# A change to a kernel

A Trainium2 kernel in Tile. Each change is traced through the code before it is run; then its result is given, and at the end why.

## The inputs

From the reference program:

~~~python
D_MODEL = 1024
BATCH = 1
SEQ = 256
DEPTH = 2
DEC_BATCH = 8
DEC_SEQ = 1
PAST_LEN = 1024
PAGE_SIZE = 128
HEAD_DIM = 64
ATT_WIDTH = D_MODEL // 2
N_HEADS = ATT_WIDTH // HEAD_DIM
N_KV = 2
HG = N_HEADS // N_KV
CMP_BLOCK = 32
CMP_STRIDE = 16
CMP_HID = 128
SLC_BLOCK = 64
N_SEL = 16
WINDOW = 512
Q_BLOCK = 128
FORCE_BONUS = 1e6
SSM_INNER = D_MODEL - ATT_WIDTH
SSM_HEAD_DIM = 64
SSM_HEADS = SSM_INNER // SSM_HEAD_DIM
SSM_GROUPS = 2
D_STATE = 64
SSM_CONV = 4
SSM_CHUNK = 128
CONV_DIM = SSM_INNER + 2 * SSM_GROUPS * D_STATE
D_FF = 2816
FFN_CONV = 3
IN_DIM = ATT_WIDTH + 6 * N_KV * HEAD_DIM + 3 * N_HEADS + SSM_INNER + CONV_DIM + SSM_HEADS
EPS = 1e-6
NEG = -1e30
BIG_POS = 2 ** 30
SCALE = HEAD_DIM ** -0.5
kernel_name = 'nsa_mamba2_hymba_convffn_decode_step'
_first_inputs = setup_inputs
_narrow_inputs = setup_inputs
~~~

The reference program's inputs, by name, type and shape:

~~~text
x_prompt: float32 [1, 256, 1024]
x_sample: float32 [8, 1, 1024]
cache_cmp_k: float32 [2, 80, 128, 2, 64]
cache_cmp_v: float32 [2, 80, 128, 2, 64]
cache_slc_k: float32 [2, 80, 128, 2, 64]
cache_slc_v: float32 [2, 80, 128, 2, 64]
state_win_k: float32 [2, 8, 512, 2, 64]
state_win_v: float32 [2, 8, 512, 2, 64]
state_ssm: float32 [2, 8, 8, 64, 64]
state_ssm_conv: float32 [2, 8, 3, 768]
state_ffn_conv: float32 [2, 8, 2, 2816]
page_table: int32 [8, 8]
c_prompt: float32 [1, 1024]
c_sample: float32 [8, 1024]
ada_w: float32 [2, 1024, 6144]
ada_b: float32 [2, 6144]
norm1_g: float32 [2, 1024]
norm2_g: float32 [2, 1024]
w_in: float32 [2, 1024, 2592]
cmpk_w1: float32 [2, 32, 64, 128]
cmpk_b1: float32 [2, 128]
cmpk_w2: float32 [2, 128, 64]
cmpv_w1: float32 [2, 32, 64, 128]
cmpv_b1: float32 [2, 128]
cmpv_w2: float32 [2, 128, 64]
ssm_conv_w: float32 [2, 4, 768]
ssm_conv_b: float32 [2, 768]
dt_bias: float32 [2, 8]
a_log: float32 [2, 8]
d_skip: float32 [2, 8]
ssm_norm_g: float32 [2, 512]
w_out: float32 [2, 1024, 1024]
ffn_w_up: float32 [2, 1024, 5632]
ffn_conv_w: float32 [2, 3, 2816]
ffn_conv_b: float32 [2, 2816]
ffn_w_down: float32 [2, 2816, 1024]
final_g: float32 [1024]
~~~

## The kernel

This version passes the check below. Parts that the changes do not touch are left out, as marked.

~~~python
from contextlib import ExitStack
import numpy as np
import concourse.bass as bass
import concourse.tile as tile
from concourse import mybir
from concourse._compat import with_exitstack
F32 = mybir.dt.float32
F32R = mybir.dt.float32r
I32 = mybir.dt.int32
AF = mybir.ActivationFunctionType
OP = mybir.AluOpType
AX = mybir.AxisListType
ET = mybir.EngineType
NL = 2
D = 1024
TP = 256
NS = 8
T = TP + NS
KC = 8
NFF = 22
PAST = 1024
NPG = 8
NPOOL = 80
NCMP = 63
EPS = 1e-6
TINY = 1.1754943508222875e-38
GELU_C = 0.7978845608028654
CONST_W = {}
from itertools import chain
ADA_BUFS = {"cmp": 3, "att": 2, "ffn": 4}
def _const_array():
    parts = []
    def add(name, a):
        a = np.asarray(a, np.float32)
        b = np.zeros((128, a.shape[1]), np.float32)
        b[:a.shape[0]] = a
        CONST_W[name] = (sum(x.shape[1] for x in parts), b.shape[1])
        parts.append(b)
    i = np.arange(128)
    slopes = 2.0 ** -(np.arange(8) + 1.0)
    r = i
    c4, rr = r // 32, r % 32
    live = rr < 16
    sp, h = rr // 8, rr % 8
    g = h // 4
    smp = 2 * c4 + sp
    slope = np.where(live, slopes[h], 0.0)
    add("ident", np.eye(128))
# ... lines 49 to 52 left out
    same = (smp[:, None] == smp[None, :]) & (g[:, None] == g[None, :]) & live[:, None] & live[None, :]
    add("two", np.eye(2).reshape(1, 4).repeat(128, 0))
    add("same", same)
    q, k = i[:, None], i[None, :]
# ... lines 57 to 76 left out
    add("gmask", gm)
    add("rmask", np.stack([live & (sp == s) for s in range(2)], 1))
    sel = np.zeros((8, 128))
    sel[smp[live], i[live]] = 1.0
# ... lines 81 to 83 left out
    add("sum4", np.tile(np.eye(32), (4, 1)))
    add("iota", np.broadcast_to(np.arange(16.0), (128, 16)))
    return np.concatenate(parts, 1)
CONSTS = _const_array()
@with_exitstack
def decode_step(ctx, tc, I, O):
    nc = tc.nc
    pinned = set()
    class Pinned:
        def __init__(self, name, engine):
            self.name, self.engine = name, engine
        def __getattr__(self, op):
            f = getattr(self.engine, op)
            def emit(*a, **k):
                ins = f(*a, **k)
                if self.name in pinned:
                    tc.keep_in_program_order(ins)
                return ins
            return emit
    V, S, G, PE = [Pinned(*z) for z in (("DVE", nc.vector), ("ACT", nc.scalar), ("POOL", nc.gpsimd), ("PE", nc.tensor))]
    P = ctx.enter_context(tc.tile_pool(name="sb", bufs=1))
    PS = ctx.enter_context(tc.tile_pool(name="ps", bufs=1, space=bass.MemoryType.PSUM))
    uid = [0]
    pools = [P]
    pools_names = ["sb"]
    def begin(name):
        c = tc.tile_pool(name=name, bufs=1, reuse_waits="tile")
        pools.append(c.__enter__())
        pools_names.append(name)
        return c
    def end(c):
        pools.pop()
        pools_names.pop()
        c.__exit__(None, None, None)
    def sb(shape, tag, bufs=1, dt=F32, pool=None):
        uid[0] += 1
        return (pool or P).tile([128] + list(shape), dt, tag=tag, bufs=bufs, name=f"{tag}_{uid[0]}")
    def ps(tag, bufs):
        uid[0] += 1
        return PS.tile([128, 512], F32, tag=tag, bufs=bufs, name=f"ps{tag}_{uid[0]}")
    def at():
        return ps("at", BANKS[0])
    def mm():
        return ps("mm", BANKS[1])
    def sx():
        return ps("at", BANKS[0])
    def fl():
        return ps("fl", 1)
    def s1(n=288):
        return sb([n], "s1", 6)
    def ph(shape, tag, bufs=1, dt=F32):
        return sb(shape, tag, bufs, dt, pools[-1])
    def small(shape, bufs=1, tag=None):
        return sb(shape, tag, bufs, F32, pools[-1])
    load = Pinned("SP", nc.sync).dma_start
    store = nc.gpsimd.dma_start
    cst = sb([CONSTS.shape[1]], "cst")
    K = {n: cst[:, o:o + w] for n, (o, w) in CONST_W.items()}
    ident, ones = K["ident"], K["one"].to_broadcast([128, 128])
    pt = P.tile([1, NS * NPG], I32, name="pt", tag="pt")
    load(pt, I["pt"])
    cT = s1()[:, :256].rearrange("p (a b) -> p a b", a=KC)
    load(cT, I["cT"])
    x = sb([KC, T], "x")
    th = s1()[:, :256].rearrange("p (a b) -> p a b", a=KC)
# ... lines 149 to 154 left out
    def split(src, hi, lo):
        S.activation(hi, src, AF.Copy)
        V.tensor_tensor(lo, src, hi.bitcast(F32), op=OP.subtract)
    def wsplit(src):
        hi = sb([KC, 128], "whi", WB[0], F32R)
        lo = sb([KC, 128], "wlo", WB[1], F32R)
        split(src, hi, lo)
        return hi, lo
    def gemm8(out, w, a, a0=0, first=True, last=True, n=KC):
        whi, wlo = w
        ahi, alo = a
        for k in range(n):
            PE.matmul(out, whi[:, k, :], ahi[:, a0 + k, :], start=first and k == 0, stop=False)
            PE.matmul(out, whi[:, k, :], alo[:, a0 + k, :], start=False, stop=False)
            PE.matmul(out, wlo[:, k, :], ahi[:, a0 + k, :], start=False, stop=last and k == n - 1)
    def together(calls):
        for n, (out, w, a, start, stop) in enumerate(calls):
            if n == 0:
                PE.matmul(out, w, a, start=start, stop=stop)
                continue
            with tc.high_priority():
                tc.keep_in_program_order(PE.matmul(out, w, a, start=start, stop=stop))
    def rsqrt(m, y, t, ti):
        V.tensor_scalar(ti.bitcast(I32), m.bitcast(I32), 1, None, op0=OP.logical_shift_right)
        V.tensor_scalar(y.bitcast(I32), ti.bitcast(I32), -1.0, float(0x5F3759DF), op0=OP.mult, op1=OP.add)
        for _ in range(3):
            V.tensor_tensor(t, y, y, op=OP.mult)
            V.scalar_tensor_tensor(t, t, -0.5, m, op0=OP.mult, op1=OP.mult)
            V.scalar_tensor_tensor(y, t, 1.5, y, op0=OP.add, op1=OP.mult)
    rows = sb([384], "row")
    G.memset(rows, 1.0)
    def inv_roots(acc, n, scale):
# ... lines 187 to 194 left out
        for i in range(n):
            o = mm()[:, :T]
            for c in range(3):
                w = min(128, T - 128 * c)
                PE.matmul(o[:, 128 * c:128 * c + w], y[:w, n * c + i:n * c + i + 1].to_broadcast([w, 128]), ident[:w, :w],
                          start=True, stop=True)
            out.append(o)
        return out
    SUMS = []
    def square(k):
        sq = s1()[:, :T]
        S.activation(sq, x[:, k, :], AF.Square)
        if k == 0:
            SUMS.append(rows[:, :T])
            G.tensor_copy(SUMS[-1], sq)
        elif k < KC - 1:
            G.tensor_tensor(SUMS[-1], SUMS[-1], sq, op=OP.add)
        else:
            acc = at()[:1, :T]
            PE.matmul(acc, K["one"], SUMS[-1], start=True, stop=False)
            PE.matmul(acc, K["one"], sq, start=False, stop=True)
            SUMS[-1] = acc
    def norm(a, sh, hi, lo):
        rs, = inv_roots(SUMS[-1], 1, 1.0 / D)
        ts = sb([KC, NS], "ts", 1)
        V.tensor_tensor(ts, x[:, :, TP:], a[:, :, 1:9], op=OP.mult)
        V.tensor_tensor(ts, ts, rs[:, TP:].unsqueeze(1).to_broadcast([128, KC, NS]), op=OP.mult)
        V.tensor_tensor(ts, ts, sh[:, :, 1:9], op=OP.add)
        S.activation(hi[:, :, TP:], ts, AF.Copy)
        V.tensor_tensor(lo[:, :, TP:], ts, hi[:, :, TP:].bitcast(F32), op=OP.subtract)
        for k in range(KC):
            t = s1()[:, :TP]
            V.scalar_tensor_tensor(t, x[:, k, :TP], a[:, k, 0:1], rs[:, :TP], op0=OP.mult, op1=OP.mult)
            S.activation(hi[:, k, :TP], t, AF.Identity, bias=sh[:, k, 0:1])
            V.scalar_tensor_tensor(lo[:, k, :TP], t, sh[:, k, 0:1], hi[:, k, :TP].bitcast(F32), op0=OP.add,
                                   op1=OP.subtract)
    def residual(m, out, gate):
        V.scalar_tensor_tensor(x[:, m, :TP], out[:, :TP], gate[:, m, 0:1], x[:, m, :TP], op0=OP.mult, op1=OP.add)
        t = sb([NS], "rt", 2)
        V.tensor_tensor(t, out[:, TP:T], gate[:, m, 1:9], op=OP.mult)
        V.tensor_tensor(x[:, m, TP:], x[:, m, TP:], t, op=OP.add)
    def wtile(src):
        t = sb([KC, 128], "st", WB[2])
        load(t, src)
        return t
    def load_pages(dst, src, s, a0, n, p0=0, pn=NPG):
        _, ids = nc.values_load_multi_w_load_instructions(
            pt[0:1, s * NPG + p0:s * NPG + p0 + pn], engines=[ET.SP], min_val=0, max_val=NPOOL - 1,
            skip_runtime_bounds_check_because="page ids of the pool")
        for i, v in enumerate(ids):
            load(dst[:, i], src[bass.ds(v, 1), :, a0:a0 + n, :].rearrange("o p a f -> (o p) a f"))
    MOD = {}
    def run(gen):
        for _ in gen:
            pass
    def ada(l, js):
        if l not in MOD:
            MOD[l] = sb([48, 9], "mod", 2)
            b = sb([48], "adab", 2)
            load(b, I["adab"][l])
            MOD[l, "b"] = b
        for j in js:
            acc = fl()[:, :256]
            for kk in range(0, KC, 2):
                two = []
                for k in (kk, kk + 1):
                    name = pools_names[-1]
                    t = sb([4, 256], "ada", ADA_BUFS[name[:3]], F32, pools[-2] if name == "attn1" else pools[-1])
                    load(t, I["ada"][l, j, k])
                    two.append((k, t))
                together([(acc[32 * g:32 * g + 32, :], cs[:, k, :], t[:, g, :], k == 1, k == KC - 2)
                          for k, t in reversed(two) for g in range(4)])
                yield
            m = sb([256], "adam", 1)
            S.activation(m, acc, AF.Copy)
            tr = fl()
            for i in range(2):
                PE.transpose(tr[:, i * 128:(i + 1) * 128], m[:, i * 128:(i + 1) * 128], ident)
            V.tensor_tensor(MOD[l][:, 8 * j:8 * j + 8, :].rearrange("p (g i) m -> p g i m", g=4),
                            tr[:, :256].rearrange("p (i g m) -> p g i m", i=2, g=4)[:, :, :, 0:9],
                            MOD[l, "b"][:, 8 * j:8 * j + 8].rearrange("p (g i) -> p g i", g=4)
                            .unsqueeze(3).to_broadcast([128, 4, 2, 9]), op=OP.add)
    def gain(l, j, ng):
        a = sb([KC, 9], "gain", 2)
        V.scalar_tensor_tensor(a, MOD[l][:, 8 * j:8 * j + 8, :], 1.0, ng.unsqueeze(2).to_broadcast([128, KC, 9]),
                               op0=OP.add, op1=OP.mult)
        return a
    PAR = {}
    def params(l):
        w = I["par"].shape[2]
        t = sb([w], "par", 2)
        load(t, I["par"][l])
        o = 0
        p = {}
        for name, shape in PAR_SHAPES:
            n = int(np.prod(shape))
            v = t[:, o:o + n]
            o += n
            p[name] = v if len(shape) == 1 else v.rearrange(
                {2: "p (a b) -> p a b", 3: "p (a b c) -> p a b c"}[len(shape)],
                **dict(zip("ab", shape[:-1])))
        h = sb([6 * 5 + NFF * 4], "halfw", 2)
        V.tensor_scalar(h[:, :30], t[:, PAR_OFF["convw"]:PAR_OFF["convw"] + 30], 0.5, None, op0=OP.mult)
        V.tensor_scalar(h[:, 30:], t[:, PAR_OFF["ffnw"]:PAR_OFF["ffnw"] + NFF * 4], 0.5, None, op0=OP.mult)
        p["convh"] = h[:, :30].rearrange("p (a b) -> p a b", a=6)
        p["ffnh"] = h[:, 30:].rearrange("p (a b) -> p a b", a=NFF)
        w2 = sb([2, 64], "w2h", 2)
        V.tensor_scalar(w2, p["cw2"], 0.5, None, op0=OP.mult)
        p["w2h"] = w2
        PAR[l] = p
    def gelu2(u, n):
        for a in range(0, n, 252):
            b = min(n, a + 252)
            t = s1()[:, :b - a]
            S.activation(t, u[:, a:b], AF.Square)
            V.tensor_scalar(t, t, 0.044715, 1.0, op0=OP.mult, op1=OP.add)
            V.tensor_tensor(t, t, u[:, a:b], op=OP.mult)
            S.activation(t, t, AF.Tanh, scale=GELU_C)
            V.scalar_tensor_tensor(u[:, a:b], t, 1.0, u[:, a:b], op0=OP.add, op1=OP.mult)
    CMP = {}
    def compress(l, both, bufs):
# ... lines 316 to 319 left out
        W = {}
        def weights(kv):
            whi = ph([16, 128], f"cwh{kv * both}", 1, F32R)
            wlo = ph([16, 128], f"cwl{kv * both}", 1, F32R)
            for ab in range(2):
                split(wtile(I["cw1"][l, kv, :, 8 * ab:8 * ab + 8, :]), whi[:, 8 * ab:8 * ab + 8, :],
                      wlo[:, 8 * ab:8 * ab + 8, :])
            W[kv] = (whi, wlo)
        def pages(s, kv, n):
            t = ph([NPG, 2 if both else 1, 128], "cpg", bufs)
            load_pages(t[:, :, :n], I["cmpc"][l], s, kv, n)
            return t
        def unit(kv, sp, raws):
            whi, wlo = W[kv]
            acc = ps("o", 1)
            o = acc[:, :252].rearrange("p (s n) -> p s n", s=2)
            first = True
            for jh in range(2):
                chi = sb([4, 2, 128], "whi", WB[0], F32R)
                clo = sb([4, 2, 128], "wlo", WB[1], F32R)
                for s in range(2):
                    src = raws[s].rearrange("p a (j m) -> p j a m", j=8)[:, jh * 4:jh * 4 + 4]
                    dhi, dlo = [z[:, :, s, :].rearrange("p j (q m) -> p j q m", q=NPG) for z in (chi, clo)]
                    S.activation(dhi, src, AF.Copy)
                    V.tensor_tensor(dlo, src, dhi.bitcast(F32), op=OP.subtract)
                for j in range(4):
                    for ab in range(2):
                        jj = ab * 8 + jh * 4 + j
                        a0 = 2 * ab
                        for w, d in ((whi, chi), (whi, clo), (wlo, chi)):
                            PE.matmul(o, w[:, jj, :], d[:, j, :, a0:a0 + 126], start=first,
                                      stop=(jh == 1 and j == 3 and ab == 1 and w is wlo))
                            first = False
            hid = ph([2, 126], "hid", 2)
            S.activation(hid, o, AF.Identity, bias=p["cb1"][:, kv:kv + 1])
            gelu2(hid.rearrange("p s n -> p (s n)"), 252)
            return kv, sp, hid
        def second(kv, sp, hid):
            hv = hid.rearrange("p s (n g) -> p g s n", g=2)
            o = sx()
            if kv == 0:
                for g in range(2):
                    PE.matmul(o[64 * g:64 * g + 64, :126].rearrange("p (s n) -> p s n", s=2), p["w2h"][:, 0, :],
                              hv[:, g], start=True, stop=True)
                S.activation(kc[:, 2 * sp:2 * sp + 2, :], o[:, :126].rearrange("p (s n) -> p s n", s=2), AF.Copy)
                return
            for s in range(2):
                for g in range(2):
                    PE.matmul(o[:NCMP, s * 128 + g * 64:s * 128 + g * 64 + 64], hv[:, g, s], p["w2h"][:, 1, :],
                              start=True, stop=True)
            S.activation(vc[:NCMP, 2 * sp:2 * sp + 2, :], o[:NCMP, :256].rearrange("p (s n) -> p s n", s=2), AF.Copy)
        late = None
        order = [(kv, sp) for sp in range(4) for kv in range(2)] if both else [(kv, sp) for kv in range(2) for sp in range(4)]
        for kv, sp in order:
            if kv not in W:
                weights(kv)
            if not both:
                raws = [pages(s, kv, 1)[:, :, 0, :] for s in (2 * sp, 2 * sp + 1)]
            elif kv == 0:
                pair = [pages(s, 0, 2 if sp else 1) for s in (2 * sp, 2 * sp + 1)]
            elif sp == 0:
                for s in range(2):
                    load_pages(pair[s][:, :, 1:], I["cmpc"][l], s, 1, 1)
            if both:
                raws = [r[:, :, kv, :] for r in pair]
            new = unit(kv, sp, raws)
            if late:
                second(*late)
            late = new
            yield
        second(*late)
    def mtile(src, h, out=None):
        out = mm() if out is None else out
        gemm8(out[:, :T], wsplit(wtile(src)), h)
        return out
    def layer(l, A, pa, early, done, side, fill):
        p = PAR[l]
        def pha(shape, tag, bufs=1, dt=F32):
            return sb(shape, tag, bufs, dt, A)
        mod = MOD[l]
        hhi = sb([KC, T], "hhi", 1, F32R)
        hlo = sb([KC, T], "hlo", 1, F32R)
        norm(gain(l, 1, p["ng1"]), mod[:, 0:8, :], hhi, hlo)
        h = (hhi, hlo)
        for _ in range(GAP[l]):
            next(side, None)
        pb = begin(f"attn{l}") if early is None else None
        def slot(tag, shape, dt=F32):
            return sb(shape, tag, dict(whi=WB[0], wlo=WB[1], st=WB[2])[tag], dt)
        order = (0, 2, 4, 6, 1, 3, 5, 7)
        ring = []
        def fetch():
            n = len(ring)
            i, s = n // NS, order[n % NS]
            if i > 2:
                return
            t = ph([1024], "page", PAGES)
            if i == 2:
                load(t, I["wst"][l, s])
                v = t.rearrange("p (a c f) -> p a c f", a=2, c=4)
                ring.append((v[:, 0], v[:, 1]))
            else:
                v = t.rearrange("p (c a f) -> p c a f", a=2, c=4)
                load_pages(v, I["slcc"][l], s, 0, 2, 4 * i, 4)
                ring.append((v[:, :, 0, :], v[:, :, 1, :]))
        first = iter(()) if early is None else early()
        w = sb([KC, 32], "st", WB[2])
        load(w, I["wgd"][l])
        o = mm()
        for k4 in range(0, KC, 4):
            for n in range(2):
                for c in range(4):
                    PE.matmul(o[32 * c:32 * c + 32, :T], w[:, k4 + c, :], h[n][:, k4 + c, :].bitcast(F32),
                              start=k4 == 0 and n == 0, stop=k4 > 0 and n == 1)
        S.activation(rows[:, :T], o[:, :T], AF.Copy)
        gdp = at()
        gdv = gdp[:, :96].rearrange("p (t c) -> p t c", t=3)
        for t in range(3):
            PE.matmul(gdv[:, t, :], rows[:, t * 128:(t + 1) * 128], K["sum4"], start=True, stop=True)
        gates = pha([3, 24], "gates", 1)
        S.activation(gates, gdv[:, :, :24], AF.Exp, scale=-1.0)
        V.tensor_scalar(gates, gates, 1.0, None, op0=OP.add)
        V.reciprocal(gates, gates)
        dt = pha([3, 8], "dt", 1)
        V.tensor_tensor(dt, gdv[:, :, 24:32], p["dtb"].unsqueeze(1).to_broadcast([128, 3, 8]), op=OP.add)
        mx, sz, sy, sa = [pha([3, 8], f"sp{i}") for i in range(4)]
        V.tensor_scalar(mx, dt, 0.0, None, op0=OP.max)
        V.scalar_tensor_tensor(sz, mx, -2.0, dt, op0=OP.mult, op1=OP.add)
        S.activation(sz, sz, AF.Exp)
        V.tensor_scalar(sy, sz, 2.0, None, op0=OP.add)
        V.reciprocal(sy, sy)
        V.tensor_tensor(sz, sz, sy, op=OP.mult)
        V.tensor_tensor(sy, sz, sz, op=OP.mult)
        V.tensor_scalar(sa, sy, 1.0 / 15.0, None, op0=OP.mult)
        for d in (13.0, 11.0, 9.0, 7.0, 5.0, 3.0):
            V.scalar_tensor_tensor(sa, sa, 1.0 / d, sy, op0=OP.add, op1=OP.mult)
# ... lines 456 to 461 left out
        cst_in = pha([6, 32], "cstin", 1)
        load(cst_in, I["convst"][l])
        cout = pha([6, 35], "cout", 1)
        xc = pha([6, 288], "xc", 1)
        for m in range(6):
            if m % SX == 0:
                next(side, None)
            for _ in range(EARLY):
                next(first, None)
            o = mtile(I["win"][l, 10 + m], h)
            r = sb([291], "xr", 2)
# ... lines 473 to 483 left out
            V.scalar_tensor_tensor(xc[:, m, :], t, 1.0, a, op0=OP.add, op1=OP.mult)
        store(O["conv"][l], cout)
        zz = pha([4, T], "zz", 1)
        def gating():
            for m in range(4):
# ... lines 489 to 496 left out
                yield
            outs.append(sb([KC, T], "hhi", 1, F32R))
            outs.append(sb([KC, T], "hlo", 1, F32R))
        q = pha([4, T], "q", 1)
        kv = pha([6, T], "kv", 1)
        for m in list(range(4, 10)) + list(range(4)):
            if m % SQ == 0:
                next(side, None)
            for _ in range(EARLY):
                next(first, None)
            if pb is not None and len(ring) < PAGES:
                fetch()
            o = mtile(I["win"][l, m], h)
            if m < 4:
                S.activation(q[:, m, :], o[:, :T], AF.Copy, scale=0.125)
            else:
                S.activation(kv[:, m - 4, :], o[:, :T], AF.Copy)
        store(O["kv"][l], kv)
        vt = pha([2, 2, 128], "vt", 1)
        vn = pha([2, 128], "vn", 1)
        for b, m in ((0, 3), (1, 5)):
# ... lines 518 to 522 left out
            S.activation(vn[:8, b], o[:8, 256:384], AF.Copy)
        run(first)
        run(side)
        if pb is None:
            done()
            pb = begin(f"attn{l}")
        def samples():
            for sp in range(2):
                for g in range(2):
                    V.tensor_copy(qz[64 * g:64 * g + 64, sp::2, 8 * sp + 4 * g:8 * sp + 4 * g + 4],
                                  q[64 * g:64 * g + 64, :, TP + sp::2].rearrange("p j c -> p c j"))
            kc, vc = CMP[l]
            rgp = sx()
# ... lines 536 to 551 left out
            V.tensor_copy(slf, selfp[:, :2])
            while len(ring) < PAGES:
                fetch()
            pc = small([NCMP], 1, "pc")
# ... lines 556 to 587 left out
            def base(i, sc):
                G.iota(sc, pattern=[[1, 512]], base=(-1024, -512, -512)[i], channel_multiplier=0,
                       allow_small_or_imprecise_dtypes=True)
                if i == 2:
                    V.tensor_scalar(sc, sc, K["slope"], None, op0=OP.mult)
                    return
                v = sc.rearrange("p (b k) -> p b k", k=64)
                V.scalar_tensor_tensor(v, v, K["slope"], pen[:, 8 * i:8 * i + 8].unsqueeze(2).to_broadcast([128, 8, 64]),
                                       op0=OP.mult, op1=OP.add)
            def scores(i, sc):
                o = sx()
                for n, s in enumerate(order):
                    c = s // 2
                    PE.matmul(o[32 * c:32 * c + 32, :], qz[:, s, :], ring[NS * i + n][0], start=s % 2 == 0, stop=s % 2 == 1)
                V.tensor_tensor(sc, sc, o, op=OP.add)
            def transposed(sc, pT):
                o = mm()
                for j in range(4):
                    PE.transpose(o[:, j * 128:(j + 1) * 128], sc[:, j * 128:(j + 1) * 128], ident)
                S.activation(pT, o.rearrange("p (a b) -> p a b", a=4), AF.Copy)
            def values(i, pT, out, cmp=False):
                Ov = mm()[:, :256].rearrange("p (s f) -> p s f", s=2)
                for sp in range(2):
                    if cmp:
                        for c in range(4):
                            rows = slice(32 * c, 32 * c + 32)
                            PE.matmul(Ov[rows, sp, :], pcT[:NCMP, rows], vc[:NCMP, 2 * c + sp, :], start=sp == 0, stop=False,
                                      skip_group_check=True)
                    for ch in range(4):
                        for c in range(4):
                            rows = slice(32 * c, 32 * c + 32)
                            PE.matmul(Ov[rows, sp, :], pT[:, ch, rows], ring[NS * i + 4 * sp + c][1][:, ch, :],
                                      start=sp == 0 and ch == 0 and not cmp, stop=sp == 1 and ch == 3, skip_group_check=True)
                    for c in range(4):
                        fetch()
                if out is None:
                    out = small([128], 1, "ov" + "s-w"[i])
                    V.tensor_scalar(out, Ov[:, 0, :], K["rmask"][:, 0:1], None, op0=OP.mult)
                else:
                    V.scalar_tensor_tensor(out, Ov[:, 0, :], K["rmask"][:, 0:1], out, op0=OP.mult, op1=OP.add)
                V.scalar_tensor_tensor(out, Ov[:, 1, :], K["rmask"][:, 1:2], out, op0=OP.mult, op1=OP.add)
# ... lines 629 to 633 left out
            for i in range(2):
# ... lines 635 to 641 left out
                if i == 0:
# ... lines 643 to 645 left out
                    V.tensor_tensor(sm[:, 4:5], sm[:, 2:3], sm[:, 3:4], op=OP.add)
                else:
                    V.tensor_scalar(sm[:, 5:6], sm[:, 0:1], -1.0, sm[:, 1:2], op0=OP.mult, op1=OP.min)
                    V.tensor_tensor(sm[:, 6:7], sm[:, 5:6], sm[:, 1:2], op=OP.subtract)
# ... lines 650 to 769 left out
        def prompt():
# ... lines 771 to 798 left out
            def transposed(sc):
                out = []
                for g in range(2):
                    o = mm()
                    for a in range(3):
                        PE.transpose(o[:, a * 128:(a + 1) * 128], sc[:, g, a, :], ident)
                    out.append(ph([3, 128], "pT2", 2))
                    S.activation(out[g], o[:, :384].rearrange("p (a b) -> p a b", a=3), AF.Copy)
                return out
            def values(pT, acc, b):
                for a in range(2):
                    for g in range(2):
                        gs = slice(64 * g, 64 * g + 64)
                        PE.matmul(acc[gs, 128 * a:256], vt[:, b, a, gs], pT[g][:, 2 * a:2 + a, :], start=b == 0 and a == 0,
                                  stop=False)
            waiting, pT3 = [], None
            for i in range(8 + LAG):
                if pT3 is not None:
                    for g in range(2):
                        gs = slice(64 * g, 64 * g + 64)
# ... lines 819 to 821 left out
                if i < 8:
                    waiting.append(scores(i // 2, i % 2, (2, 4)[i % 2]))
                yield
                if i < LAG:
# ... lines 826 to 829 left out
                j, b = divmod(i - LAG, 2)
                pT = transposed(waiting.pop(0))
                yield
                if b == 0:
# ... lines 834 to 836 left out
                if b == 1:
                    run(blk)
                    run(gates_z)
                    o = at()
                    for z in range(4):
                        PE.transpose(o[:15, z * 128:(z + 1) * 128], branch["p"][:, 4 * (z // 2) + j, z % 2, :], ident)
                    pT3 = ph([2, 256], "pT3", 1)
                    S.activation(pT3[:15], o[:15].rearrange("p (g t) -> p g t", g=2), AF.Copy)
                yield
# ... lines 846 to 848 left out
            split(acc, outs[0][:, j, :TP], outs[1][:, j, :TP])
        y = ph([4, T], "y", 1)
        spare = [slot(n, [KC, 128], F32R) for n in ("whi", "wlo")]
        outs = []
        def mb():
            return ps("at", BANKS[0])
        def space_prompt():
# ... lines 856 to 858 left out
            V.tensor_copy(cum, csp[:, :16].rearrange("p (t h) -> p t h", t=2))
            cbee = ph([1024], "mam", 2).rearrange("p (a b c) -> p a b c", a=2, b=4)
            cb = cbee[:, 0].rearrange("p (g c) l -> p g c l", g=2)
            for g in range(2):
# ... lines 863 to 868 left out
                S.activation(cb[:, g], o[:, :256].rearrange("p (c l) -> p c l", c=2), AF.Copy)
            xdt = ph([1024], "mam", 2).rearrange("p (a b c) -> p a b c", a=2, b=8)
            xw = slot("st", [2, 8, 64])
            bt = ph([2, 128], "bt", 1)
            for c in range(2):
                o = mb()
# ... lines 875 to 886 left out
            LM = []
            for c in range(2):
                lm = slot(("whi", "wlo")[c], [8, 128])
                LM.append(lm)
                for hh in range(2):
                    o = mb()
# ... lines 893 to 913 left out
            for c in range(2):
                for g in range(2):
                    PE.matmul(stp[64 * g:64 * g + 64, c * 256:(c + 1) * 256], bt[:, c, 64 * g:64 * g + 64],
                              xw[:, c, 4 * g:4 * g + 4, :], start=True, stop=True)
            hs = ph([4, 64], "hs", 1)
            S.activation(hs, stp[:, 0:256].rearrange("p (h e) -> p h e", h=4), AF.Copy)
            hf = ph([4, 64], "hf", 1)
            V.tensor_tensor(hf, hs, dec.unsqueeze(2).to_broadcast([128, 4, 64]), op=OP.mult)
            V.tensor_tensor(hf, hf, stp[:, 256:512].rearrange("p (h e) -> p h e", h=4), op=OP.add)
            store(O["ssmp"][l], hf.rearrange("p h e -> p (h e)"))
            yield
            for g in range(2):
# ... lines 926 to 942 left out
        def space_samples():
# ... lines 944 to 968 left out
            ys = small([4, NS], 1, "ys")
            bds = [ph([1024], "mam", 2) for _ in range(2)]
            for g in range(2):
                V.tensor_tensor(bds[g][:8].rearrange("p (b s n) -> p b s n", b=2, s=NS),
                                bc[:8, :, 64 * g:64 * g + 64].unsqueeze(2).to_broadcast([8, 2, NS, 64]),
                                ident[:8, :8].unsqueeze(1).unsqueeze(3).to_broadcast([8, 2, NS, 64]), op=OP.mult)
            for g in range(2):
                yield
                h0 = slot("st", [2, NS, 64])
                load(h0, I["ssm"][l, :, 2 * g:2 * g + 2])
                G.tensor_tensor(h0, h0, dec_s[:, 2 * g:2 * g + 2, :].unsqueeze(3).to_broadcast([128, 2, NS, 64]), op=OP.mult)
                u = slot("st", [2, NS, 64])
                for b in range(2):
# ... lines 982 to 985 left out
                    for i in range(2):
                        if b == 0:
                            V.tensor_tensor(u[:, i], dtx[:, 2 * g + i, :].unsqueeze(2).to_broadcast([128, NS, 64]), ov_,
                                            op=OP.mult)
                        else:
                            V.tensor_tensor(u[:, i], h0[:, i], ov_, op=OP.mult)
                    if b == 0:
                        G.tensor_tensor(h0, h0, u, op=OP.add)
                        store(O["ssms"][l, :, 2 * g:2 * g + 2], h0)
                V.tensor_reduce(ys[:, 2 * g:2 * g + 2, :], u, axis=AX.X, op=OP.add)
            V.tensor_copy(y[:, :, TP:], ys)
        def gate():
            run(gates_z)
            acc = at()[:2, :T]
            for g in range(2):
                for i in range(2):
# ... lines 1002 to 1007 left out
                    S.activation(sq, y[:, m, :], AF.Square)
                    PE.matmul(acc, K["two"][:, 2 * g:2 * g + 2], sq, start=m == 0, stop=m == 3)
            yield
            roots = inv_roots(acc, 2, 1.0 / 256)
# ... lines 1012 to 1018 left out
            for m in range(KC):
                yield
                w = slot("st", [4, 128])
                load(w, I["wout"][l, m, :, 4:])
                i = 4 * (m % 2)
                hi, lo = [z[:, i:i + 4] for z in spare]
# ... lines 1025 to 1027 left out
                residual(m, o, mod[:, 16:24, :])
        blk = blocks()
        gates_z = gating()
        bg = dict(S=samples(), P=prompt(), M=chain(space_prompt(), space_samples(), gate()), B=blk, Z=gates_z, A=chain(*fill))
        pinned.update(PINS)
        for c in SEQ[l]:
            next(bg[c], None)
        while bg:
            for c in CYCLE:
                if c in bg and next(bg[c], bg) is bg:
                    del bg[c]
        pinned.clear()
        end(pb)
        end(pa)
        for m in range(KC):
            w = slot("st", [4, 128])
            load(w, I["wout"][l, m, :, :4])
            hi, lo = [slot(n, [4, 128], F32R) for n in ("whi", "wlo")]
            split(w, hi, lo)
            o = mm()
            gemm8(o[:, :T], (hi, lo), outs, 0, n=4)
            if m:
                square(m - 1)
            residual(m, o, mod[:, 16:24, :])
        square(KC - 1)
        hhi = sb([KC, T], "hhi", 1, F32R)
        hlo = sb([KC, T], "hlo", 1, F32R)
        norm(gain(l, 4, p["ng2"]), mod[:, 24:32, :], hhi, hlo)
        h = (hhi, hlo)
        pf = begin(f"ffn{l}")
        fst = ph([NFF, 24], "fst", 1)
        load(fst, I["ffnst"][l])
        fout = ph([NFF, 26], "fout", 1)
        AH = [ph([KC, T], "act", 6, F32R) for _ in range(3)]
        AL = [ph([KC, T], "act", 6, F32R) for _ in range(3)]
        bg = [compress(l + 1, 0, 4), chain(ada(l, (5,)), ada(l + 1, (0, 1)))] if l + 1 < NL else [iter(()), ada(l, (5,))]
        old = [(a, s) for a in range(NL) for s in range(NS)] if l + 1 == NL else []
        for f in range(NFF):
            if f % 2 == 0:
                next(bg[0], None)
            if f % 2 == 0 or f < 4:
                next(bg[1], None)
            o = mtile(I["wup"][l, 2 * f], h)
            r = sb([282], "xr", 2)
            G.memset(r[:, 0:2], 0.0)
            G.tensor_copy(r[:, 258:282], fst[:, f, :])
            S.activation(r[:, 2:258], o[:, :TP], AF.Copy)
            S.activation(r[:, 260:282:3], o[:, TP:T], AF.Copy)
            G.tensor_copy(fout[:, f, :], r[:, 256:282])
            if old and f >= 2:
                a, i = old.pop()
                tc.keep_in_program_order(store(O["wst"][a, i], I["wst"][a, i]))
            a = sb([280], "xa", 2)
            S.activation(a, r[:, 0:280], AF.Identity, scale=p["ffnh"][:, f, 0:1], bias=p["ffnh"][:, f, 3:4])
            for k in range(1, 3):
                V.scalar_tensor_tensor(a, r[:, k:k + 280], p["ffnh"][:, f, k:k + 1], a, op0=OP.mult, op1=OP.add)
            t = s1()[:, :280]
            S.activation(t, a, AF.Tanh)
            V.scalar_tensor_tensor(a, t, 1.0, a, op0=OP.add, op1=OP.mult)
            o = mtile(I["wup"][l, 2 * f + 1], h, at())
            u = s1()[:, :T]
            V.tensor_tensor(u[:, :TP], a[:, :TP], o[:, :TP], op=OP.mult)
            V.tensor_tensor(u[:, TP:], a[:, 258:280:3], o[:, TP:T], op=OP.mult)
            split(u, AH[f // 8][:, f % 8, :], AL[f // 8][:, f % 8, :])
        store(O["ffn"][l], fout)
        for b in bg:
            run(b)
        rest = ada(l + 1, (2, 3)) if l + 1 < NL else iter(())
        steps = DOWN
        o = None
        for b in range(NFF):
                if b % 2 == 0 and steps:
                    steps -= 1
                    next(rest, None)
                whi, wlo = wsplit(wtile(I["wdn"][l, b]))
                for i in range(8):
                    m, k = divmod(b * 8 + i, NFF)
                    if k == 0:
                        o = mm()
                    ah, al = AH[k // 8][:, k % 8, :], AL[k // 8][:, k % 8, :]
                    PE.matmul(o[:, :T], whi[:, i, :], ah, start=k == 0, stop=False)
                    PE.matmul(o[:, :T], whi[:, i, :], al, start=False, stop=False)
                    PE.matmul(o[:, :T], wlo[:, i, :], ah, start=False, stop=k == NFF - 1)
                    if k == NFF - 1:
                        residual(m, o, mod[:, 40:48, :])
                    if k == NFF // 2 and m:
                        square(m - 1)
        square(KC - 1)
        end(pf)
        return rest
    params(0)
    pa = begin("att0")
    A = pools[-1]
    p0 = begin("cmp0")
    units, third = compress(0, 1, 4), ada(0, (0, 1))
    for i in range(len(START)):
        next(units)
        if i == 0:
            load(cst, I["consts"])
            load(x, I["xT"])
        for _ in range(START[i]):
            next(third, None)
        if i == 1:
            for k in range(KC):
                square(k)
    run(third)
    params(1)
    rest = layer(0, A, pa, lambda: units, lambda: end(p0), ada(0, (2, 3)), [ada(0, (4,))])
    pa = begin("att1")
    layer(1, pools[-1], pa, None, lambda: None, chain(rest, ada(1, (4,))), [])
    rs, = inv_roots(SUMS[-1], 1, 1.0 / D)
    fg = sb([KC], "fg", 1)
    load(fg, I["fg"])
    for k in range(KC):
        t = s1()[:, :T]
        V.scalar_tensor_tensor(t, x[:, k, :], fg[:, k:k + 1], rs, op0=OP.mult, op1=OP.mult)
        (nc.sync, nc.scalar)[k % 2].dma_start(O["y"][:, k, :], t)
PAR_SHAPES = [("ng1", (8,)), ("ng2", (8,)), ("convw", (6, 5)), ("ffnw", (NFF, 4)), ("dtb", (8,)), ("alog", (8,)),
              ("dsk", (4,)), ("sng", (4,)), ("cb1", (2,)), ("cw2", (2, 64))]
PAR_OFF = {}
_o = 0
for _n, _s in PAR_SHAPES:
    PAR_OFF[_n] = _o
    _o += int(np.prod(_s))
WB = (3, 3, 4)
PAGES, PSC = 8, 3
BANKS = (4, 2)
LAG = 2
WAITS = (0, 0, 0, 1, 1)
SEQ = ("ZBPPMASZPZMBMZZASPSZPPPPSPZAMMMBPSPPZMMAPMMBPPMMSAPBMSPMSASPMBZSMPSPMMSPSPMMPSPPPPPMPPPMPPPMSSSPMAMPAPPMMAPPMMSMP",) * 2
CYCLE = "PMZSPAMPSMPBMZ"
GAP = (0, 0)
DOWN = 4
PINS = ()
START, EARLY = (3, 3, 2, 0), 1
SX, SZ, SQ = 1, 1, 1
RATE = (1, 1, 2, 1)
OUTS = {"y": (128, KC, T), "kv": (NL, 128, 6, T), "wst": (NL, NS, 128, 1024),
        "ssmp": (NL, 128, 256), "ssms": (NL, 128, 4, NS, 64), "conv": (NL, 128, 6, 35), "ffn": (NL, 128, NFF, 26)}
def _layout(inp):
    f = {k: np.asarray(v) for k, v in inp.items()}
    A = {}
    ca = np.ascontiguousarray
    A["consts"] = CONSTS
    A["pt"] = f["page_table"].reshape(1, -1).astype(np.int32)
    tok = np.concatenate([f["x_prompt"][0], f["x_sample"][:, 0]], 0)
    A["xT"] = ca(tok.reshape(T, KC, 128).transpose(2, 1, 0))
    c = np.concatenate([f["c_prompt"], f["c_sample"], np.zeros((23, D), np.float32)], 0)
    A["cT"] = ca(c.reshape(32, KC, 128).transpose(2, 1, 0))
    A["ada"] = ca(f["ada_w"].reshape(NL, KC, 128, 6, 4, 256).transpose(0, 3, 1, 2, 4, 5))
    A["adab"] = ca(f["ada_b"].reshape(NL, 48, 128).transpose(0, 2, 1))
    def vec(a, n):
        return a.reshape(NL, n, 128).transpose(0, 2, 1)
    dsk = np.repeat(f["d_skip"], 64, axis=1)
    rep = lambda a: np.broadcast_to(a[:, None, :], (NL, 128, a.shape[1]))
    parts = {
        "ng1": vec(f["norm1_g"], 8), "ng2": vec(f["norm2_g"], 8),
        "convw": np.concatenate([f["ssm_conv_w"], f["ssm_conv_b"][:, None]], 1).reshape(NL, 5, 6, 128).transpose(0, 3, 2, 1),
        "ffnw": np.concatenate([f["ffn_conv_w"], f["ffn_conv_b"][:, None]], 1).reshape(NL, 4, NFF, 128).transpose(0, 3, 2, 1),
        "dtb": rep(f["dt_bias"]), "alog": rep(f["a_log"]),
        "dsk": vec(dsk, 4), "sng": vec(f["ssm_norm_g"], 4),
        "cb1": np.stack([f["cmpk_b1"], f["cmpv_b1"]], 2),
        "cw2": np.stack([f["cmpk_w2"], f["cmpv_w2"]], 2),
    }
    A["par"] = ca(np.concatenate([parts[n].reshape(NL, 128, -1) for n, _ in PAR_SHAPES], 2))
    w = f["w_in"]
    qcols = w[:, :, :512].reshape(NL, D, 2, 4, 64).transpose(0, 1, 3, 2, 4).reshape(NL, D, 512)
    kvcols = w[:, :, 512:1280]
    gt = w[:, :, 1280:1304]
    z = w[:, :, 1304:1816]
    xbc = w[:, :, 1816:2584]
    dtr = w[:, :, 2584:2592]
    allc = np.concatenate([qcols, kvcols, xbc, z], 2)
    def tiles(a):
        n, kk, m = a.shape
        return ca(a.reshape(n, kk // 128, 128, m // 128, 128).transpose(0, 3, 2, 1, 4))
    A["win"] = tiles(allc)
    gd = np.concatenate([gt, dtr], 2)
# ... lines 1206 to 1213 left out
    def w1(a):
        return a.reshape(NL, 16, 2, 64, 128).transpose(0, 2, 3, 1, 4).reshape(NL, 128, 16, 128)
    A["cw1"] = ca(np.stack([w1(f["cmpk_w1"]), w1(f["cmpv_w1"])], 1))
    def cmp(a):
        b = a.reshape(NL, NPOOL, 8, 8, 2, 2, 64)
        return b.transpose(0, 1, 4, 6, 3, 2, 5).reshape(NL, NPOOL, 128, 128)
    A["cmpc"] = ca(np.stack([cmp(f["cache_cmp_k"]), cmp(f["cache_cmp_v"])], 3))
    sk = f["cache_slc_k"].reshape(NL, NPOOL, 128, 128).transpose(0, 1, 3, 2)
    sv = f["cache_slc_v"].reshape(NL, NPOOL, 128, 128)
    A["slcc"] = ca(np.stack([sk, sv], 3))
    wk = f["state_win_k"].reshape(NL, NS, 512, 128).transpose(0, 1, 3, 2)
    wv = f["state_win_v"].reshape(NL, NS, 4, 128, 128).transpose(0, 1, 3, 2, 4).reshape(NL, NS, 128, 512)
    A["wst"] = ca(np.concatenate([wk, wv], 3))
    A["ssm"] = ca(f["state_ssm"].reshape(NL, NS, 4, 128, 64).transpose(0, 3, 2, 1, 4))
    zero = np.zeros((NL, NS, 1, 768), np.float32)
# ... lines 1229 to 1235 left out
def _outputs(r):
# ... lines 1237 to 1240 left out
    for i in range(4):
        out.append(ca(kv[:, i, :TP]).reshape(NL, 1, TP, 2, 64))
        out.append(ca(kv[:, i, TP:]).reshape(NL, NS, 1, 2, 64))
    w = r["wst"].reshape(NL, NS, 128, 2, 4, 128)
    wk = w[:, :, :, 0].transpose(0, 1, 3, 4, 2).reshape(NL, NS, 512, 128)
    wv = w[:, :, :, 1].transpose(0, 1, 3, 2, 4).reshape(NL, NS, 512, 128)
    for old, i in ((wk, 4), (wv, 5)):
        out.append(ca(kv[:, i, :TP]).reshape(NL, 1, TP, 2, 64))
        out.append(np.concatenate([old[:, :, 1:], kv[:, i, TP:][:, :, None]], 2).reshape(NL, NS, 512, 2, 64))
    hf = r["ssmp"].reshape(NL, 2, 64, 4, 64).transpose(0, 1, 3, 4, 2)
    out.append(ca(hf).reshape(NL, 1, 8, 64, 64))
    out.append(ca(r["ssms"].reshape(NL, 128, 4, NS, 64).transpose(0, 3, 2, 1, 4)).reshape(NL, NS, 8, 64, 64))
    cv = r["conv"].reshape(NL, 128, 6, 35).transpose(0, 3, 2, 1).reshape(NL, 35, 768)
    out.append(ca(cv[:, None, :3]))
    out.append(ca(cv[:, 3:].reshape(NL, NS, 4, 768)[:, :, 1:]))
    fo = r["ffn"].reshape(NL, 128, NFF, 26).transpose(0, 3, 2, 1).reshape(NL, 26, 2816)
    out.append(ca(fo[:, None, :2]))
    out.append(ca(fo[:, 2:].reshape(NL, NS, 3, 2816)[:, :, 1:]))
    return tuple(out)
def kernel(**inputs):
# ... lines 1261 to 1264 left out
    I, O, feed = {}, {}, {}
    for n, a in arrays.items():
        feed[f"in_{n}_dram"] = np.ascontiguousarray(a)
        I[n] = nc.dram_tensor(f"in_{n}_dram", a.shape, mybir.dt.from_np(a.dtype), kind="ExternalInput").ap()
    for n, shape in OUTS.items():
        O[n] = nc.dram_tensor(f"out_{n}_dram", shape, F32, kind="ExternalOutput").ap()
# ... lines 1271 to 1275 left out
~~~

## The check

Each version is built for the chip and then run in the instruction-level simulator with its race detector on. The run must end, and the outputs must be finite and agree with the reference within bounds. A version can fail by a data race, a semaphore race, a deadlock, NaN or inf, wrong values, a read of memory that it has not written, or a refusal by the build. The simulator fills memory that was never written with NaN and refuses most reads of bytes that still belong to an earlier tile. Tile gives a tile its slot at its first write; tiles of one tag take their slots in the order in which the code first writes them, while other ready work may be reordered; a deadlock over slots is found when the kernel is built. The race detector takes semaphore waits and drains, with what follows from them, as order. Queue order serves between TensorE's matmuls and transposes, except in the row-tile case below; on another engine it does not order a compute instruction's write after an earlier compute instruction's read, whatever the distance. It also counts as data races, when nothing orders them, two engines on one PSUM bank and 32-partition quadrant, reads included; two matmuls from different row tiles of one tiling mode into one bank and quadrant; and two Pool instructions in which different Q7 cores both read or both write the same 16 partitions, the cores being counted from each operand's start partition. A wait on an engine's compute instruction covers its earlier compute instructions. Most reads of SBUF or PSUM bytes last written under another tensor's name are refused, padding included.

## Change 1, to the kernel above

~~~diff
--- before.py
+++ after.py
@@ -247,7 +247,7 @@
     def run(gen):
         for _ in gen:
             pass
-    def ada(l, js):
+    def ada(l, js, wide=0):
         if l not in MOD:
             MOD[l] = sb([48, 9], "mod", 2)
             b = sb([48], "adab", 2)
@@ -257,11 +257,15 @@
             acc = fl()[:, :256]
             for kk in range(0, KC, 2):
                 two = []
+                if wide:
+                    t = ph([2, 4, 256], "cpg", wide)
+                    two = [(kk, t[:, 0]), (kk + 1, t[:, 1])]
                 for k in (kk, kk + 1):
                     name = pools_names[-1]
-                    t = sb([4, 256], "ada", ADA_BUFS[name[:3]], F32, pools[-2] if name == "attn1" else pools[-1])
-                    load(t, I["ada"][l, j, k])
-                    two.append((k, t))
+                    if not wide:
+                        t = sb([4, 256], "ada", ADA_BUFS[name[:3]], F32, pools[-2] if name == "attn1" else pools[-1])
+                        two.append((k, t))
+                    load(two[k - kk][1], I["ada"][l, j, k])
                 together([(acc[32 * g:32 * g + 32, :], cs[:, k, :], t[:, g, :], k == 1, k == KC - 2)
                           for k, t in reversed(two) for g in range(4)])
                 yield
@@ -376,10 +380,7 @@
             if not both:
                 raws = [pages(s, kv, 1)[:, :, 0, :] for s in (2 * sp, 2 * sp + 1)]
             elif kv == 0:
-                pair = [pages(s, 0, 2 if sp else 1) for s in (2 * sp, 2 * sp + 1)]
-            elif sp == 0:
-                for s in range(2):
-                    load_pages(pair[s][:, :, 1:], I["cmpc"][l], s, 1, 1)
+                pair = [pages(s, 0, 2) for s in (2 * sp, 2 * sp + 1)]
             if both:
                 raws = [r[:, :, kv, :] for r in pair]
             new = unit(kv, sp, raws)
@@ -416,6 +417,7 @@
             t = ph([1024], "page", PAGES)
             if i == 2:
                 load(t, I["wst"][l, s])
+                store(O["wst"][l, s], t)
                 v = t.rearrange("p (a c f) -> p a c f", a=2, c=4)
                 ring.append((v[:, 0], v[:, 1]))
             else:
@@ -1061,7 +1063,6 @@
         AH = [ph([KC, T], "act", 6, F32R) for _ in range(3)]
         AL = [ph([KC, T], "act", 6, F32R) for _ in range(3)]
         bg = [compress(l + 1, 0, 4), chain(ada(l, (5,)), ada(l + 1, (0, 1)))] if l + 1 < NL else [iter(()), ada(l, (5,))]
-        old = [(a, s) for a in range(NL) for s in range(NS)] if l + 1 == NL else []
         for f in range(NFF):
             if f % 2 == 0:
                 next(bg[0], None)
@@ -1074,9 +1075,6 @@
             S.activation(r[:, 2:258], o[:, :TP], AF.Copy)
             S.activation(r[:, 260:282:3], o[:, TP:T], AF.Copy)
             G.tensor_copy(fout[:, f, :], r[:, 256:282])
-            if old and f >= 2:
-                a, i = old.pop()
-                tc.keep_in_program_order(store(O["wst"][a, i], I["wst"][a, i]))
             a = sb([280], "xa", 2)
             S.activation(a, r[:, 0:280], AF.Identity, scale=p["ffnh"][:, f, 0:1], bias=p["ffnh"][:, f, 3:4])
             for k in range(1, 3):
@@ -1119,18 +1117,14 @@
     pa = begin("att0")
     A = pools[-1]
     p0 = begin("cmp0")
-    units, third = compress(0, 1, 4), ada(0, (0, 1))
-    for i in range(len(START)):
+    units = compress(0, 1, 4)
+    load(x, I["xT"])
+    for k in range(KC):
+        square(k)
+    run(ada(0, (0, 1), 4))
+    load(cst, I["consts"])
+    for _ in range(FIRST):
         next(units)
-        if i == 0:
-            load(cst, I["consts"])
-            load(x, I["xT"])
-        for _ in range(START[i]):
-            next(third, None)
-        if i == 1:
-            for k in range(KC):
-                square(k)
-    run(third)
     params(1)
     rest = layer(0, A, pa, lambda: units, lambda: end(p0), ada(0, (2, 3)), [ada(0, (4,))])
     pa = begin("att1")
@@ -1159,7 +1153,7 @@
 GAP = (0, 0)
 DOWN = 4
 PINS = ()
-START, EARLY = (3, 3, 2, 0), 1
+FIRST, EARLY = 1, 1
 SX, SZ, SQ = 1, 1, 1
 RATE = (1, 1, 2, 1)
 OUTS = {"y": (128, KC, T), "kv": (NL, 128, 6, T), "wst": (NL, NS, 128, 1024),
~~~

### Trace

1. The hunks in order.
 - `ada(l, js, wide=0)`: signature only.
 - ada body: with `wide`, one `ph([2, 4, 256], "cpg", wide)` tile per pair of k replaces two "ada" tiles, and both loads go into its halves.
 - compress: pages of both K and V come in one load, `pages(s, 0, 2)`, for every sp; the later V load for sp 0 is gone.
 - fetch: adds `store(O["wst"][l, s], t)` on the Pool queue.
 - ffn: removes the DRAM to DRAM `old` stores.
 - start: `load(x)`, eight `square(k)`, `run(ada(0, (0, 1), 4))`, then `load(cst, I["consts"])`, then FIRST units.
 - constants: START becomes FIRST = 1.

2. Wide tile size. `[2, 4, 256]` is 2048 fp32, which is 8192 bytes per partition. The page tile is `[NPG, 2, 128]`, also 2048 fp32. Tag "cpg" in pool cmp0 keeps 4 slots of 8 KiB, so space does not grow. `ph` takes `pools[-1]`, which is cmp0 when the call is made.

3. Wide indices. At kk = 0, `two = [(0, t[:, 0]), (1, t[:, 1])]`; k = 0 loads `two[0][1]` and k = 1 loads `two[1][1]`. At kk = 6, `two[k - kk]` again gives 0 and 1. `t[:, g, :]` inside the comprehension rebinds t to each half, of shape [4, 256], and matches the old operand. The order reversed(two) puts k = 1 first, with start at `k == 1`, and the last matmul is k = 6, with stop at `k == KC - 2`. This is unchanged.

4. Slots of "cpg". ada writes 2 × 4 = 8 wide tiles through 4 slots, each released once its eight matmuls are done. Units then take two pages per sp, so eight pages in all, first written after the ada tiles in code order. A slot waits on readers that precede it, so no cycle appears from this tag on its own.

5. compress. Could V of sp 0 be missing? `pair` now holds both a-indices for sp 0, and kv = 1 reads `r[:, :, 1, :]` from the same pair, written by `load_pages(t[:, :, :n], ..., s, kv, n)` with kv = 0 and n = 2. That loads a0 = 0 and n = 2, so both halves are written before unit (1, 0).

6. fetch. Ring indices 16 to 23 are i = 2, with s running over `order[n % NS]`, a permutation of 0 to 7. Per layer, 8 tiles at first and 4 per sp over i = 0 and 1 give 8 + 16 = 24 fetches, so each of the 8 windows is stored once per layer, and both layers run. That covers all 16 `O["wst"]` rows, which the removed `old` list also covered (f = 2 to 17 popped 16). `t` is written by `load(t, ...)` just before the store reads it; the pair is tracked through the tile. The slot is not written again after i = 2 in that layer. The source is read as [1024] per partition, and the destination is `[128, 1024]`.

7. Units left over. FIRST = 1 takes one unit of eight; layer 0 receives the generator as `early`, pulls one per m for 6 + 10 trips, and `run(first)` ends it before `done()` closes cmp0. `CMP[l]` is read in samples, after this. The side `ada(0, (2, 3))` takes the non-wide path under name "cmp0", whose first three letters give 3 bufs.

8. SUMS. `square(7)` takes an "at" bank and holds it until norm. One unit follows, and with `late` None it runs no `second`, so no "at" bank is asked for in between by the printed lines. No cycle shows here.

9. Constants before their load. Which instructions read cst ahead of the new position of `load(cst, I["consts"])`? `K = {n: cst[:, o:o + w] ...}` makes every constant a view of cst. In `square(k)` at k = KC - 1: `PE.matmul(acc, K["one"], SUMS[-1], start=True, stop=False)` reads `K["one"]`. That is called in the loop right after `load(x, I["xT"])`, before the cst load.

10. The second reader: after four yields of j = 0, ada runs `PE.transpose(tr[:, i * 128:(i + 1) * 128], m[...], ident)` with `ident = K["ident"]`, again for j = 1. That is four transposes, all inside `run(ada(0, (0, 1), 4))`, which returns before the cst load is issued.

11. Does another line write cst earlier? The old text had its only printed write at i == 0, before `third` was advanced and before `square` at i == 1, so every reader followed it. Lines 149 to 154 are left out, and so are compress's lines 316 to 319; a second write of cst there would make the printed load redundant, and no printed line suggests it. `G.memset(rows, 1.0)` touches "row" only.

12. Could scheduling save it? Tile tracks dependencies in the order in which the code issues accesses: the matmul comes first as a read, the load later as a write, so the edge is the load waiting for the matmul, not the reverse. The matmul therefore reads bytes of cst that nobody has filled. With simulator memory at NaN, `acc` and the transposes would become NaN; the read is of memory that was never written. Since cst has its slot only at first write, the read before it may also be caught while building, or show as waits that can never be met.

13. Order of loads: Issue order on the SP queue does not help, since `load(cst)` comes later than the readers and the transfer would itself wait for them.

14. Weighing. The compress, fetch, wide and removed-store changes close. The one fault is certain on every schedule: `K["one"]` in `square(7)`, then `ident` in ada, are read before the first write of cst. The first to be met is the matmul with `K["one"]`. The forecast is a read of unwritten memory; a build refusal or a slot deadlock at that same read, or NaN being reported first, are the lesser possibilities.

Verdict before the run: it reads memory that it has not written, or goes out of bounds (chance of passing: 4 in 100).

### Result

The version read memory that it had not written, or went out of bounds.

~~~text
RuntimeError: Attempt to read data for sbuf tensor cst_1_61 (id: 6) accessed memory that's uninitialized
~~~

## Trying a fix

Steps 9 and 10 found this fault: the message names `cst_1_61` (id: 6), the tile tagged "cst", which `K["one"]` in `square(7)` and `ident` in `ada` read before its load. The load has to precede both readers; placing it after `load(x, I["xT"])` keeps x first.

~~~diff
--- before.py
+++ after.py
@@ -1120,8 +1120,8 @@
     units = compress(0, 1, 4)
     load(x, I["xT"])
+    load(cst, I["consts"])
     for k in range(KC):
         square(k)
     run(ada(0, (0, 1), 4))
-    load(cst, I["consts"])
     for _ in range(FIRST):
         next(units)
~~~

The write of cst is now issued before the matmul on `K["one"]` and the four transposes, so each waits for the transfer. No tile, slot or byte is added. The first fault may have hidden another: eight wide tiles share four "cpg" slots with the pages, seven units now fall into layer 0, and the window stores hold "page" slots longer. The recounts in steps 4, 6 and 7 hold, so a pass is likely. Chance of passing: 85 in 100.

The patched version passed the check.

The run confirms that with `cst` loaded before `square(7)` and `ada` no read of unwritten memory is left, and no slot deadlock or race showed; the patched version was not run on a chip. The patch cures the fault. It gives up one part of the change: the constants no longer load behind the wide `ada` tiles. Those tiles, the joint page loads and the window stores passed together; no run tested one alone.

## Why change 1 failed

Tile takes dependencies in the order of the code, so a later load waits for earlier reads and nothing makes them wait for it. The refusal of unwritten reads comes from the check. Before the change, the load at `i == 0` protected these lines. On a chip the reads would take whatever SBUF held, so the sums and modulation would be wrong unless those bytes already held the constants; the code's order settles that harm, though it was not run there.

The trace in hindsight. Steps 9, 10 and 12 decided it, on the order of the readers and the only printed write of `cst`. The recounts hold: 8 wide tiles through 4 slots, 24 fetches, 16 stored window rows, four transposes. Step 12 is false in "`acc` and the transposes would become NaN": the simulator refused the read, so the run ended there and no NaN was carried on. Step 14's claim that the matmul is met first remains likely only, since the message names no instruction. Steps 8 and 11 rested partly on left-out lines. The result settles step 11's doubt: no unseen line had filled the bytes of `cst` that were read. The pass of the patched version gives no sign of a fault in the wide tiles, the pages or the window stores.

To carry over. When a load of shared constants is moved later in a Tile kernel, list every view of that tile and check that the first instruction reading any view, including inside helpers and generators run up to that point, still comes after the load in the code.
